# A change to a kernel

A Trainium2 kernel in raw Bass. Each change is traced through the code before it is run; then its result is given, and at the end why.

## The inputs

From the reference program:

~~~python
D_MODEL = 1024
BATCH = 1
SEQ = 512
DEPTH = 2
HEAD_DIM = 64
DSW_GROUPS = ((128, 1), (512, 4), (2048, 16))
DSW_HEADS_PER_GROUP = 4
DSW_HEADS = DSW_HEADS_PER_GROUP * len(DSW_GROUPS)
SB_HEADS = D_MODEL // (4 * HEAD_DIM)
W_A = DSW_HEADS * HEAD_DIM
W_B = SB_HEADS * HEAD_DIM
OUT_A = DSW_HEADS_PER_GROUP * HEAD_DIM
OUT_B = W_B
N_IN = 3 * W_A + 3 * W_B + 2 * D_MODEL
BLOCK = 128
D_FF = 2816
CONV_WIDTH = 3
RMS_EPS = 1e-6
N_MEM = 256
EPS = 1e-6
SC_WIDTH = D_MODEL // 2
SC_GROUPS = 8
CONV_K = 3
POOL_WIDTH = D_MODEL // 2
POOL_WINDOWS = (2, 4, 8, 16)
POOL_GROUP = POOL_WIDTH // len(POOL_WINDOWS)
EVEN_IN = 3 * SC_WIDTH + POOL_WIDTH
EVEN_MIX = SC_WIDTH + POOL_WIDTH
ML_HEADS = 4
ML_HEAD_DIM = 128
ML_WIDTH = ML_HEADS * ML_HEAD_DIM
ML_CHUNK = 64
MLA_HEADS = 8
QK_NOPE = 64
QK_ROPE = 32
V_DIM = 64
Q_LORA = 384
KV_LORA = 256
MLA_WIDTH = MLA_HEADS * V_DIM
Q_BLOCK = 128
ROPE_THETA = 10000.0
ODD_SPLIT = tuple(int(v) for v in np.cumsum(ODD_SIZES)[:-1])
def setup_inputs(seed=0):
    out = dict(first_inputs(seed))
    for name, value in second_inputs(seed + 1).items():
        if name != "x":
            out[name + "_2"] = value
    return out
def setup_inputs(seed=0):
    import zlib
    import numpy as np
    out = dict(_drawn_inputs(seed))
    spreads = {}
    factors = {'b_gate': 8.0,
     'conv_b': 4.266,
     'norm_xattn_g_2': 8.0,
     'mem_norm_g_2': 5.883,
     'od_q_norm_g_2': 8.0,
     'od_kv_norm_g_2': 8.0,
     'od_ml_norm_g_2': 3.228}
    for name, (base, spread) in spreads.items():
        noise = np.random.default_rng([zlib.crc32(name.encode()), seed]).standard_normal(out[name].shape)
        drawn = base * np.exp(spread * noise) if base else spread * noise
        out[name] = __import__('jax').numpy.asarray(drawn.astype(out[name].dtype))
    for name, factor in factors.items():
        out[name] = (out[name] * factor).astype(out[name].dtype)
    return out
~~~

## The kernel

This version passes the check below. Parts that the changes do not touch are left out, as marked.

~~~python
from contextlib import ExitStack
import numpy as np
import concourse.bass as bass
from concourse import mybir
F32 = mybir.dt.float32
F32R = mybir.dt.float32r
I32 = mybir.dt.int32
ALU = mybir.AluOpType
ACT = mybir.ActivationFunctionType
LOG_EXP = "natural_log_exp_and_others"
AX_X = mybir.AxisListType.X
P = 128
S = 512
D = 1024
KT = D // P
# ... lines 16 to 106 left out
def chunk_starts():
    sizes = []
    for l in range(DEPTH):
        sizes += [(f"qk{l}", 8), (f"v{l}", 4), (f"gate{l}", 8), (f"br{l}", 2), (f"wo{l}", 4)]
# ... lines 111 to 126 left out
def block_program(nc, dram, out):
# ... lines 128 to 136 left out
    with ExitStack() as ctx:
# ... lines 138 to 155 left out
        h_hi = sb("h_hi", [P, KT, S], F32R)
        h_lo = sb("h_lo", [P, KT, S], F32R)
        stage = sb("stage", [P, 2, HALF])
        w_hi = sb("w_hi", [P, 2, 2 * HALF], F32R)
        w_lo = sb("w_lo", [P, 2, 2 * HALF], F32R)
        ident = const[:, C_IDENT:C_IDENT + P]
        ones = const[:, C_ONES:C_ONES + P]
        tri = const[:, C_TRI:C_TRI + P]
        later_mask = const[:, C_LATER:C_LATER + P]
        bias = const[:, C_BIAS:].rearrange("p (h n c) -> p h n c", h=SLOTS, n=PLANES)
        with ExitStack() as scope:
            x_tok = sb("x_tok", [P, TT, D], scope=scope)
            rows = sb("rows", [P, len(VEC_ROWS), P], scope=scope)
        with ExitStack() as scope:
            qk_a = sb("qk_a", [P, 12, S], scope=scope)
            qk_b = sb("qk_b", [P, 4, S], scope=scope)
            v_a = sb("v_a", [P, TT, GROUPS * SLOTS // 2, 3, HD], scope=scope)
            v_b = sb("v_b", [P, TT, W_B], scope=scope)
            gate = sb("gate", [P, 2 * KT, S], scope=scope)
            prob = sb("prob", [P, PLANES, S], scope=scope)
            top = sb("top", [P, GROUPS, S], scope=scope)
            top_all = sb("top_all", [P, S], scope=scope)
            row_max = sb("row_max", [P, 16], scope=scope)
        with ExitStack() as scope:
            o_hi = sb("o_hi", [P, 4, S], F32R, scope=scope)
            o_lo = sb("o_lo", [P, 4, S], F32R, scope=scope)
        with ExitStack() as scope:
            hid_hi = sb("hid_hi", [P, 12, S], F32R, scope=scope)
            hid_lo = sb("hid_lo", [P, 12, S], F32R, scope=scope)
            conv = sb("conv", [P, 2, S], scope=scope)
            acted = sb("acted", [P, 2, S], scope=scope)
            hid = sb("hid", [P, 2, S], scope=scope)
            square = sb("square", [P, 2, S], scope=scope)
            normed = sb("normed", [P, 2, S], scope=scope)
            square_sum = sb("square_sum", [P, S], scope=scope)
            side_rstd = sb("side_rstd", [P, S], scope=scope)
        pads = []
        def lay(*items):
            made, at = [], 0
            with ExitStack() as scope:
                for kib, name, shape, dt in items:
                    if kib * 256 > at:
                        pads.append(sb(f"gap{len(pads)}", [P, kib * 256 - at], scope=scope))
                        at = kib * 256
                    made.append(sb(name, [P, *shape], dt, scope=scope))
                    at += int(np.prod(shape))
            return made
        g_c, gated, pooled, y_hi, y, window, pool_w, y_lo = lay(
            (8, "g_c", [4, S], F32), (16, "gated", [4, S], F32),
# ... lines 205 to 210 stand in the diff
            (16, "mem_hi", [KT, N_MEM], F32R), (24, "mem_lo", [KT, N_MEM], F32R),
            (32, "k_x", [4, N_MEM], F32), (36, "v_x", [N_MEM // P, S], F32), (40, "q_x", [4, S], F32),
            (72, "x_prob", [2, 4 * N_MEM], F32), (80, "x_turned", [2, 2 * S], F32),
            (96, "mem_tok", [N_MEM // P, D], F32))
        xo_hi, xo_lo = lay((0, "xo_hi", [4, S], F32R), (8, "xo_lo", [4, S], F32R))
        (cq_hi, cq_lo, ckv_hi, ckv_lo, k_rope, cos, sin, latent, g_i, g_f, g_sum, g_top, g_one, a_col,
         ml_w, ml_sw, ml_diag, ml_0, ml_1, ml_2, ml_3, ml_floor, q_m, k_m, v_ml, sig_o) = lay(
            (0, "cq_hi", [3, S], F32R), (6, "cq_lo", [3, S], F32R), (12, "ckv_hi", [2, S], F32R),
            (16, "ckv_lo", [2, S], F32R), (20, "k_rope", [S], F32), (22, "cos", [S], F32), (24, "sin", [S], F32),
            (26, "latent", [5, S], F32), (36, "g_i", [S], F32), (38, "g_f", [S], F32), (40, "g_sum", [S], F32),
            (42, "g_top", [S], F32), (44, "g_one", [S], F32), (46, "a_col", [16], F32),
            (47, "ml_w", [1280], F32), (52, "ml_sw", [1280], F32), (57, "ml_diag", [S], F32),
            (60, "ml_0", [S], F32), (62, "ml_1", [S], F32), (64, "ml_2", [S], F32), (66, "ml_3", [S], F32),
            (68, "ml_floor", [2, S], F32),
            (72, "q_m", [4, S], F32), (80, "k_m", [4, S], F32), (88, "v_ml", [TT, S], F32),
            (96, "sig_o", [4, S], F32))
        q_h, v_h, m_prob, m_turned, k_h, rotated = lay(
            (26, "q_h", [MLA_HEADS, S], F32), (42, "v_h", [TT, S], F32), (50, "m_prob", [2, 1280], F32),
            (60, "m_turned", [2, 1280], F32), (72, "k_h", [MLA_HEADS, S], F32), (88, "rotated", [MLA_HEADS, S], F32))
        pos, angle, turns, rest, rest_abs = lay(
            (47, "pos", [S], I32), (49, "angle", [S], F32), (51, "turns", [S], F32), (53, "rest", [S], F32),
            (55, "rest_abs", [S], F32))
        RR = slice(NOPE, QK_DIM)
        branch_in = normed
        square_f, sum_f = lay((72, "square_f", [2, S], F32), (76, "sum_f", [S], F32))
        with ExitStack() as scope:
            x_out = sb("x_out", [P, TT, D], scope=scope)
        o_b = v_a[:, :, :, :, :].rearrange("p t a b c -> p (t a b c)")[:, 0:2 * S].rearrange("p (n c) -> p n c", n=2)
        merged = prob
        o_a = qk_a[:, 2:4, :]
        ST = [0, S, 2 * S - P, 3 * S - 3 * P]
        ST_N = [S - P * kb for kb in range(TT)]
        prob_flat = prob[:, :, :].rearrange("p n c -> p (n c)")
        log_ones = (v_a[:, :, :, :, :].rearrange("p t a b c -> p (t a b c)")[:, 2 * S:2 * S + 1280], prob_flat[:, 0:1280])
        log_sig = top[:, :, :].rearrange("p n c -> p (n c)")[:, 0:1280]
        log_stay = qk_a[:, 8:11, :].rearrange("p n c -> p (n c)")[:, 0:1280]
        landed = [sem("part0_landed"), sem("part1_landed")]
        w_hi_done, w_lo_done = sem("w_hi_done"), sem("w_lo_done")
        w_used = sem("w_used")
        m_free = sem("m_free")
        tokens_landed, inputs_landed, bias_landed = sem("tokens_landed"), sem("inputs_landed"), sem("bias_landed")
        turned, turned_out = sem("turned"), sem("turned_out")
        ones_set, consts_set = sem("ones_set"), sem("consts_set")
        square_done, square_added, spread_done, root_done, rstd_done = (
            sem("square_done"), sem("square_added"), sem("spread_done"), sem("root_done"), sem("rstd_done"))
# ... lines 256 to 269 left out
        br_full, br_free, merged_done, mg_hi_done, mg_lo_done = (
            sem("br_full"), sem("br_free"), sem("merged_done"), sem("mg_hi_done"), sem("mg_lo_done"))
# ... lines 272 to 317 left out
        def result(kind, h):
            if kind == "mla":
                lo = (h % 2) * HD
                return h_hi[lo:lo + HD, 4 + h // 2, :], h_lo[lo:lo + HD, 4 + h // 2, :], slice(lo, lo + HD)
# ... lines 322 to 355 left out
        def _(sp):
# ... lines 357 to 402 left out
            for l in range(DEPTH):
# ... lines 404 to 422 left out
                c0 = start[f"wo{l}"][0]
# ... lines 424 to 498 left out
        def _(pe):
# ... lines 500 to 512 left out
            def operand(hi, lo, n=S):
                def at(k):
                    return hi[:, k, 0:n], lo[:, k, 0:n]
                return at
            hidden = operand(hid_hi, hid_lo)
            normal = operand(h_hi, h_lo)
# ... lines 519 to 521 left out
            def two_tiles(c, s, rhs, k, widths=(P, P), n=S):
                chunk_in(c)
                for m in range(2):
                    last = product(M[2 * s + m][0:widths[m], 0:n], weight(s, m, widths[m]), rhs, k)
                last.then_inc(w_used, 1)
# ... lines 527 to 550 left out
            def first_tiles(c, s, rhs, split, n=S, order=range(KT)):
                chunk_in(c)
                for j, k in enumerate(order):
                    pe.wait_ge(split[0], split[1] + j + 1)
                    b_hi, b_lo = rhs(k)
                    for m in range(2):
                        bank = M[2 * s + m][:, 0:n]
                        a_hi, a_lo = weight(s, m)(k)
                        pe.matmul(bank, a_hi, b_hi, start=(j == 0), stop=False)
                        pe.matmul(bank, a_hi, b_lo, start=False, stop=False)
                        last = pe.matmul(bank, a_lo, b_hi, start=False, stop=(j == KT - 1))
                last.then_inc(w_used, 1)
            def normed_tiles(name, n_norm):
                c0, n = start[name]
                first_tiles(c0, 0, normal, tiles_of(n_norm))
                norm(n_norm)
                two_tiles(c0 + 1, 1, normal, KT)
                with pe.Fori(1, n // 2) as i:
                    for s in range(2):
                        two_tiles(i * 2 + (c0 + s), s, normal, KT)
            def feed_forward(l, n_norm):
                for half, (f0, n) in enumerate(HALVES):
# ... lines 573 to 575 left out
                    else:
                        with pe.Fori(0, n // 2) as i:
                            for s in range(2):
                                two_tiles(i * 2 + (c0 + s), s, normal, KT)
# ... lines 580 to 674 left out
            def gate_tile(l, j, m, k0=0, k1=KT):
# ... lines 676 to 678 left out
                last = product(M[2 * (c % 2) + m][:, :], weight(c % 2, m), normal, KT, k0, k1)
# ... lines 680 to 688 left out
                last.then_inc(turned, 1)
            pe.wait_ge(inputs_landed, 16 * INPUTS)
            pe.wait_ge(turned_out, KT - 2)
            for g, (at, n) in enumerate(VEC_ROWS):
                last = pe.transpose(A[1][:, at:at + n], rows[0:n, g, :], ident[0:n, 0:n])
            last.then_inc(turned, 1)
            for l in range(DEPTH):
                if l == 0:
                    pe.wait_ge(turned_out, KT + 1)
                normed_tiles(f"qk{l}", 2 * l)
                c0 = start[f"v{l}"][0]
                token_major(c0, 0, h_hi, h_lo, KT, TT)
                pe.wait_ge(perm_done, (l + 1) * 2 * KT)
                for g in (1, 2):
                    token_major(c0 + g, g % 2, hp_hi, hp_lo, KT, TT)
                token_major(c0 + 3, 1, h_hi, h_lo, KT, TT)
                for h in range(SLOTS):
                    mixture_head(l, h)
                for h in range(SLOTS):
                    stick_head(l, h)
                c0 = start[f"br{l}"][0]
                def branch_product(j, ab):
                    n, m = divmod(j, 4)
                    def branch(k):
                        o = ab * HALF + k * S + m * P
                        return w_hi[:, n, o:o + P], w_lo[:, n, o:o + P]
                    def mixed(k):
                        return o_hi[:, 2 * ab + k, :], o_lo[:, 2 * ab + k, :]
                    return product(M[2 * (j % 2) + ab][:, :], branch, mixed, 2)
                chunk_in(c0)
                pe.wait_ge(o_lo_done, 2 * l + 1)
                for j in range(2):
                    pe.wait_ge(br_free, l * KT + j + 1)
                    if j == 1:
                        pe.wait_ge(m_free, c0 + 2)
                    branch_product(j, 0)
                pe.wait_ge(o_lo_done, 2 * l + 2)
                for j in range(KT):
                    n, m = divmod(j, 4)
                    if j == 4:
                        pe.wait_ge(w_lo_done, 2 * (c0 + n) + 2)
                    if j >= 2:
                        pe.wait_ge(br_free, l * KT + j + 1)
                        branch_product(j, 0)
# ... lines 733 to 743 stand in the diff
                n0 = AT0[kind]
                def score(h):
                    for i in range(TT - 1, 0, -1):
                        scores(h, i, head_banks(h)[i])
                    if h >= 2:
                        pe.wait_ge(at_out, n0 + h - 1)
                    scores(h, 0, head_banks(h)[0]).then_inc(at_scores, 1)
                score(0)
                for h in range(heads):
                    if h + 1 < heads:
                        score(h + 1)
                    bank = head_banks(h)
                    pe.wait_ge(at_norm, n0 + h + 1)
                    for kt in range(key_tiles):
                        for i in range(first_q[kt] // P, TT):
                            last = pe.transpose(bank[kt][:, i * P:(i + 1) * P],
                                                prob_[:, h % 2, at[i] + kt * P:at[i] + (kt + 1) * P], ident)
                    last.then_inc(at_turned, 1)
                    pe.wait_ge(at_back, n0 + h + 1)
                    rows_ = result(kind, h)[2]
                    for kt in range(key_tiles):
                        last = pe.matmul(bank[0][rows_, first_q[kt]:], values(h, kt),
                                         turned_[:, h % 2, turned_at[kt]:turned_at[kt] + S - first_q[kt]],
                                         start=(kt == 0), stop=(kt == key_tiles - 1))
                    last.then_inc(at_pv, 1)
            def memory_beside(l, n):
                if n == 0:
                    pe.wait_ge(mem_landed, 16 * (N_MEM // P) * (l + 1))
                    for k in range(KT):
                        for t in range(N_MEM // P):
                            last = pe.transpose(memory_tile(k)[:, t * P:(t + 1) * P], mem_tok[:, t, k * P:(k + 1) * P],
                                                ident)
                        if k % 2 == 1:
                            last.then_inc(mem_turned, 1)
                if n == 1:
                    pe.wait_ge(mem_lo_done, KT * (l + 1))
                    pe.wait_ge(mem_col, l + 1)
                    for t in range(N_MEM // P):
                        last = pe.transpose(A[0][:, t * P:(t + 1) * P], side_col[:, t:t + 1].broadcast_to([P, P]), ident)
                    last.then_inc(mem_spread, 1)
            def cross_attention(l):
                c0 = start[f"xkv{l}"][0]
                n0 = AT0[f"x{l}"]
                memory = operand(mem_hi, mem_lo, N_MEM)
                for n in range(2):
                    two_tiles(c0 + n, n, memory, KT, n=N_MEM)
# ... lines 790 to 795 left out
                two_tiles(c0, 0, normal, KT)
# ... lines 797 to 816 left out
                attended = operand(xo_hi, xo_lo)
# ... lines 818 to 824 left out
                product(M[2][:, :], weight(1, 0), normal, KT)
# ... lines 826 to 828 left out
                product(M[3][:, :], weight(1, 1), normal, KT).then_inc(w_used, 1)
# ... lines 830 to 855 left out
            for n in range(8):
                if n == 0:
                    first_tiles(c0, 0, normal, tiles_of(MIX[0]))
# ... lines 859 to 861 left out
                else:
                    two_tiles(c0 + n, n % 2, normal, KT)
# ... lines 864 to 871 left out
            mixed = operand(y_hi, y_lo)
            first_tiles(c0, 0, mixed, (ev_y_lo, 0), order=Y_ORDER)
            memory_beside(0, 0)
            for n in range(1, 4):
                two_tiles(c0 + n, n % 2, mixed, KT)
# ... lines 877 to 879 left out
            first_tiles(c0, 0, normal, tiles_of(MIX[1]))
            norm(MIX[1])
            for n in range(1, 4):
                two_tiles(c0 + n, n % 2, normal, KT)
            for n in range(2):
                token_major(c0 + 4 + n, n, h_hi, h_lo, KT, TT)
            for n in range(2):
                two_tiles(c0 + 6 + n, n, normal, KT)
            c0 = start["od_lat"][0]
            for n in range(4):
                two_tiles(c0 + n, n % 2, normal, KT, widths=(P, QK_DIM) if n == 2 else (P, P))
# ... lines 891 to 933 left out
            for n in range(4):
                two_tiles(start["od_uq"][0] + n, n % 2, operand(cq_hi, cq_lo), 3, widths=(QK_DIM, QK_DIM))
            for n in range(4):
                two_tiles(start["od_ukv"][0] + n, n % 2, operand(ckv_hi, ckv_lo), 2)
# ... lines 938 to 957 left out
            for n in range(4):
                two_tiles(start["od_out"][0] + n, n % 2, normal, KT)
# ... lines 960 to 970 left out
        def _(pool):
            for l in range(DEPTH):
                pool.wait_ge(w_used, start[f"qk{l}"][0] + 3)
                for k in range(KT):
                    pool.wait_ge(h_lo_done, split_norm(2 * l) + k + 1)
                    pool.tensor_copy(as_residue(hp_hi[:, k, :], 1), by_residue(h_hi[:, k, :], 1)).then_inc(perm_done, 1)
                    pool.tensor_copy(as_residue(hp_lo[:, k, :], 1), by_residue(h_lo[:, k, :], 1)).then_inc(perm_done, 1)
        @block.scalar
        def _(act):
            def split_hi(c, s, n=HALF):
                act.wait_ge(w_used, c + 1)
                for part in range(2):
                    act.wait_ge(landed[part], c * 16 + 16)
                    act.activation(w_hi[:, s, part * HALF:part * HALF + n], stage[:, part, 0:n], ACT.Copy)\
# ... lines 985 to 997 left out
            def gained_hi(n, k, src=x, hi=h_hi, tokens=S):
                act.activation(hi[:, k, 0:tokens], src[:, k, 0:tokens], ACT.Copy, scale=gain_at(n, k)).then_inc(h_hi_done, 1)
# ... lines 1000 to 1004 left out
            def splits_and_squares(name, n_norm, n_split=None, held=False, beside=None):
                c0, n = start[name]
                per_chunk = KT // n
                n_split = n_norm if n_split is None else n_split
                def chunk(c, s, k):
                    split_hi(c + 2, s)
                    act.wait_ge(m_free, c + 3)
                    for m in range(per_chunk):
                        squared(n_norm, k + m, (s * per_chunk + m) % 2)
                        if n_norm == FINAL:
                            final_squared(k + m, (s * per_chunk + m) % 2)
                        if not held:
                            gained_hi(n_split, k + m)
                chunk(c0, 0, 0)
                if beside is not None:
                    memory_hi(beside)
                chunk(c0 + 1, 1, per_chunk)
                if beside is not None:
                    act.wait_ge(mem_spread, beside + 1)
                    act.activation(side_rstd[:, 0:N_MEM], A[0][:, 0:N_MEM], ACT.Copy).then_inc(mem_row, 1)
                if n > 4:
                    with act.Fori(1, n // 2 - 1) as i:
                        for s in range(2):
                            chunk(i * 2 + (c0 + s), s, i * (2 * per_chunk) + s * per_chunk)
                chunk(c0 + n - 2, 0, KT - 2 * per_chunk)
                chunk(c0 + n - 1, 1, KT - per_chunk)
                for k in range(KT if held else 0):
                    gained_hi(n_split, k)
            def memory_hi(l):
                for k in range(KT):
                    act.wait_ge(mem_turned, KT // 2 * l + k // 2 + 1)
                    act.activation(mem_hi[:, k, :], memory_tile(k), ACT.Copy, scale=col("mem_norm_g_2", l * KT + k))\
# ... lines 1037 to 1065 left out
            def norm(n, hi):
                before = normed_tiles_before(n)
                norm_rows(n, side_rstd)
                for k in range(NORMS[n][0]):
                    act.wait_ge(normed_done, before + k + 1)
                    act.activation(hi[:, k, :], normed[:, k % 2, :], ACT.Copy).then_inc(h_hi_done, 1)
            def feed_forward(l, kind, next_norm):
                for half, (f0, n) in enumerate(HALVES):
                    c0 = start[f"up{l}{half}"][0]
                    u0 = up_counts(l, half)
                    with act.Fori(0, n // 2) as i:
                        for s in range(2):
# ... lines 1078 to 1091 left out
                            act.activation(hid_hi[:, i * 2 + s, :], hid[:, s, :], ACT.Copy).then_inc(hid_hi_done, 1)
                    if half == 0:
                        splits(f"down{l}{half}")
                    elif sum(start[f"down{l}{half}"]) < chunks:
                        act.preload_act_table_set(LOG_EXP)
                        splits_and_squares(f"down{l}{half}", next_norm, MIX[0] if next_norm == FINAL else None)
# ... lines 1098 to 1118 left out
            def mixture_head(l, h):
# ... lines 1120 to 1125 left out
                for g in range(GROUPS):
                    act.activation(nat(top[:, g, :], g), over(A[g][:, :], g), ACT.Copy).then_inc(max_copied, 1)
                if h:
                    gate_split(l, h - 1)
                for plane in range(PLANES):
                    act.wait_ge(turned_plane, PLANES * n + plane + 1)
                    skip = P if plane == 1 else 0
                    act.activation(prob[:, plane, skip:], A[plane][:, skip:], ACT.Copy).then_inc(plane_back, 1)
# ... lines 1134 to 1140 left out
                act.wait_ge(den_step, n + 1)
                act.activation(top[lo:lo + HD, 1, :], top[lo:lo + HD, 1, :], ACT.Exp, scale=-1.0)\
                   .then_inc(den_done, 1)
            def stick_head(l, h):
                n = l * SLOTS + h
                log_one = log_ones[h % 2]
                act.wait_ge(z_done, n + 1)
                if h >= 2:
                    act.wait_ge(st_pv, n - 1)
                for bank, at, width in ((A[0], 0, S), (A[1], S, S - P), (A[2], 2 * S - P, S - P)):
                    act.activation(log_one[:, at:at + width], bank[:, 0:width], ACT.Abs, scale=HD ** -0.5)\
                       .then_inc(st_act, 1)
                act.wait_ge(st_act, 4 * n + 3)
                act.activation(log_one, log_one, ACT.Exp, scale=-1.0).then_inc(st_act, 1)
                act.wait_ge(st_act, 4 * n + 4)
                act.activation(log_one, log_one, ACT.Ln, bias=1.0).then_inc(log_done, 1)
                gate_split(l, SLOTS + h - 1)
                gate_sigmoid(l, SLOTS + h - 1)
                act.wait_ge(st_arg, n + 1)
                act.activation(log_one, log_sig, ACT.Exp).then_inc(st_exp, 1)
            split_hi(0, 0)
            split_hi(1, 1)
            act.preload_act_table_set(LOG_EXP)
            for k in range(KT):
                act.wait_ge(turned_out, k + 1)
                squared(0, k, k % 2)
            act.wait_ge(consts_set, 3)
            for k in range(KT):
                gained_hi(0, k)
            for l in range(DEPTH):
                norm_rows(2 * l)
                norm_columns(2 * l, rstd_col, 2 * TT)
                for stage_name in (f"qk{l}", f"v{l}"):
                    splits(stage_name)
                for h in range(SLOTS):
                    mixture_head(l, h)
                for h in range(SLOTS):
                    stick_head(l, h)
                    if h == 0:
                        act.wait_ge(o_done, (l + 1) * SLOTS)
                        act.activation(o_hi[:, 0:2, :], o_a[:, :, :], ACT.Copy).then_inc(o_hi_done, 1)
                act.wait_ge(a_free, (l + 1) * SLOTS)
                act.activation(o_hi[:, 2:4, :], o_b[:, :, :], ACT.Copy).then_inc(o_hi_done, 1)
                gate_split(l, 2 * SLOTS - 1)
                gate_sigmoid(l, 2 * SLOTS - 1)
# ... lines 1186 to 1195 stand in the diff
            def attend(kind):
                heads, key_tiles, widths, at, turned_at, first_q, prob_, turned_, scale = attention(kind)
                n0 = AT0[kind]
                def exps(h):
                    act.wait_ge(at_max, n0 + h + 1)
                    for i in range(TT):
                        last = act.activation(prob_[:, h % 2, at[i]:at[i] + widths[i]],
                                              head_banks(h)[i][:, 0:widths[i]], ACT.Exp,
                                              bias=neg_max[:, 4 * (h % 2) + i:4 * (h % 2) + i + 1], scale=scale,
                                              accum_out=soft_den[:, 4 * (h % 2) + i:4 * (h % 2) + i + 1])
                    last.then_inc(at_exp, 1)
                exps(0)
                for h in range(heads):
                    act.wait_ge(at_turned, n0 + h + 1)
                    for kt in range(key_tiles):
                        last = act.activation(turned_[:, h % 2, turned_at[kt]:turned_at[kt] + S - first_q[kt]],
                                              head_banks(h)[kt][:, first_q[kt]:], ACT.Copy)
                    last.then_inc(at_back, 1)
                    if h + 1 < heads:
                        exps(h + 1)
                    act.wait_ge(at_pv, n0 + h + 1)
                    hi, _, rows_ = result(kind, h)
                    act.activation(hi, head_banks(h)[0][rows_, :], ACT.Copy).then_inc(at_hi, 1)
            def straight_splits(name):
                c0, n = start[name]
                for c in range(c0, c0 + n):
                    split_after(c, c % 2)
            def cross_attention(l):
                n0 = AT0[f"x{l}"]
                c0 = start[f"xkv{l}"][0]
                split_after(c0, 0)
                split_after(c0 + 1, 1)
                norm_rows(XATTN[l])
                split_after(c0 + 2, 0)
                split_after(c0 + 3, 1)
                c0 = start[f"xq{l}"][0]
                split_after(c0, 0)
                def exps(h):
                    act.wait_ge(at_max, n0 + h + 1)
                    for i in range(TT):
                        j = 4 * (h % 2) + i
                        last = act.activation(x_prob[:, h % 2, i * N_MEM:(i + 1) * N_MEM], cross_scores(h, i), ACT.Exp,
                                              bias=neg_max[:, j:j + 1], scale=P ** -0.5, accum_out=soft_den[:, j:j + 1])
                    last.then_inc(at_exp, 1)
                def back(h):
                    act.wait_ge(at_turned, n0 + h + 1)
                    for kt in range(N_MEM // P):
                        last = act.activation(x_turned[:, h % 2, kt * S:(kt + 1) * S], cross_banks[h][kt][:, :], ACT.Copy)
                    last.then_inc(at_back, 1)
                def attended_hi(h):
                    act.wait_ge(at_pv, n0 + h + 1)
                    act.activation(xo_hi[:, h, :], cross_banks[h][0][:, :], ACT.Copy).then_inc(at_hi, 1)
# ... lines 1248 to 1260 left out
                splits_and_squares(f"xo{l}", FFN[l])
                norm_rows(FFN[l])
                feed_forward(2 + l, "silu", MIX[1] if l == 0 else LAST_NORM)
            def round_y(t):
                act.wait_ge(ev_y, t + 1)
                act.activation(y_hi[:, Y_ORDER[t], :], y[:, t % 2, :], ACT.Copy).then_inc(ev_y_hi, 1)
# ... lines 1267 to 1275 left out
            splits_and_squares("ev_out", XATTN[0], beside=0)
# ... lines 1277 to 1331 left out
            for h in range(ML_HEADS):
# ... lines 1333 to 1347 left out
                act.activation(h_hi[:, h, :], ml_2[:, :], ACT.Copy).then_inc(ml_hi, 1)
# ... lines 1349 to 1351 left out
            act.activation(k_h[RR, :, :], k_rope[RR, :].unsqueeze(1).broadcast_to([ROPE, MLA_HEADS, S]), ACT.Copy)\
# ... lines 1353 to 1355 left out
            splits_and_squares("od_out", XATTN[1], held=True, beside=1)
# ... lines 1357 to 1359 left out
        def _(dve):
            def split_lo(c, s, n=HALF):
                for part in range(2):
                    dve.wait_ge(w_hi_done, c * 2 + (part + 1))
                    dve.tensor_tensor(w_lo[:, s, part * HALF:part * HALF + n], stage[:, part, 0:n],
                                      w_hi[:, s, part * HALF:part * HALF + n].bitcast(F32), ALU.subtract)\
# ... lines 1366 to 1385 left out
            def norm(n, src, hi, lo, gain):
# ... lines 1387 to 1395 left out
                for k in range(kt):
# ... lines 1397 to 1399 left out
                    dve.tensor_tensor(lo[:, k, :], normed[:, k % 2, :], hi[:, k, :].bitcast(F32), ALU.subtract)\
                       .then_inc(h_lo_done, 1)
            def gained_lo(n, k, src=x, hi=h_hi, lo=h_lo, tokens=S):
                dve.wait_ge(h_hi_done, k + (split_norm(n) + 1))
                dve.scalar_tensor_tensor(lo[:, k, 0:tokens], src[:, k, 0:tokens], gain_at(n, k),
                                         hi[:, k, 0:tokens].bitcast(F32), ALU.mult, ALU.subtract).then_inc(h_lo_done, 1)
# ... lines 1406 to 1409 left out
            def memory_lo(l):
                for k in range(KT):
                    dve.wait_ge(mem_hi_done, KT * l + k // 2 * 2 + 2)
                    dve.scalar_tensor_tensor(mem_lo[:, k, :], memory_tile(k), col("mem_norm_g_2", l * KT + k),
                                             mem_hi[:, k, :].bitcast(F32), ALU.mult, ALU.subtract).then_inc(mem_lo_done, 1)
            def add_residual(name, n_norm, n_split=None, held=False, beside=None, banks=None):
                c0, n = start[name]
                per_chunk = KT // n
                n_split = n_norm if n_split is None else n_split
                clear_sum(n_norm)
                if n_norm == FINAL:
                    dve.memset(sum_f[:, :], 0.0).then_inc(final_added, 1)
                def chunk(c, s, k, pair=None):
                    dve.wait_ge(w_used, c + 3)
                    for m in range(per_chunk):
                        bank = pair[m] if pair else M[2 * s + m]
                        added = dve.tensor_tensor(x[:, k + m, :], x[:, k + m, :], bank[:, :], ALU.add)
                    added.then_inc(m_free, 1)
                    split_lo(c + 2, s)
                    for m in range(per_chunk):
                        add_square(n_norm, k + m, (s * per_chunk + m) % 2)
                        if n_norm == FINAL:
                            add_final_square(k + m, (s * per_chunk + m) % 2)
                        if not held:
                            gained_lo(n_split, k + m)
                if banks or beside is not None:
                    for j in range(n):
                        chunk(c0 + j, j % 2, j * per_chunk, banks[j] if banks else None)
                        if j == 0 and beside is not None:
                            memory_lo(beside)
                else:
                    with dve.Fori(0, n // 2) as i:
                        for s in range(2):
                            chunk(i * 2 + (c0 + s), s, i * (2 * per_chunk) + s * per_chunk)
                for k in range(KT if held else 0):
                    gained_lo(n_split, k)
            def feed_forward(l, kind, n_norm, next_norm):
                dve.wait_ge(rstd_done, n_norm + 1)
                for half, (f0, n) in enumerate(HALVES):
                    c0 = start[f"up{l}{half}"][0]
                    u0 = up_counts(l, half)
                    with dve.Fori(0, n // 2) as i:
                        for s in range(2):
# ... lines 1453 to 1473 left out
                            dve.tensor_tensor(hid_lo[:, i * 2 + s, :], hid[:, s, :],
                                              hid_hi[:, i * 2 + s, :].bitcast(F32), ALU.subtract)\
# ... lines 1476 to 1483 left out
                    if half == 1 and c0 + count < chunks:
                        add_residual(f"down{l}{half}", next_norm, MIX[0] if next_norm == FINAL else None)
# ... lines 1486 to 1509 left out
            def mixture_head(l, h):
# ... lines 1511 to 1531 left out
                dve.tensor_tensor(blocks, blocks, row_max[:, :].unsqueeze(2).broadcast_to([P, 16, P]), ALU.subtract)\
# ... lines 1533 to 1541 left out
                dve.tensor_tensor(top[:, :, :], top[:, :, :], top_all[:, :].unsqueeze(1).broadcast_to([P, GROUPS, S]),
                                  ALU.subtract).then_inc(top_shift, 1)
# ... lines 1544 to 1563 left out
            def stick_head(l, h):
# ... lines 1565 to 1576 left out
                dve.tensor_tensor(log_sig, log_sig, log_one, ALU.subtract).then_inc(st_dve, 1)
# ... lines 1578 to 1600 left out
                if h == 0:
                    dve.wait_ge(o_hi_done, 2 * l + 1)
                    dve.tensor_tensor(o_lo[:, 0:2, :], o_a[:, :, :], o_hi[:, 0:2, :].bitcast(F32), ALU.subtract)\
# ... lines 1604 to 1626 left out
            for l in range(DEPTH):
                dve.memset(v_a[:, :, :, 1, :], 1.0).then_inc(ones_set, 1)
                dve.wait_ge(rstd_done, 2 * l + 1)
                c0 = start[f"qk{l}"][0]
                for j in range(8):
                    c = c0 + j
                    dve.wait_ge(w_used, c + 3)
                    for m in range(2):
                        if j < 6:
                            g = j % 3
                            dst = as_residue(qk_a[:, 2 * j + m, :], g)
                        else:
                            g = 0
                            dst = qk_b[:, 2 * (j - 6) + m, :]
                        last = dve.tensor_tensor(dst, by_residue(M[2 * (c % 2) + m][:, :], g), by_residue(rstd[:, :], g),
                                                 ALU.mult)
                    last.then_inc(m_free, 1)
                    split_after(c, c % 2)
                c0 = start[f"v{l}"][0]
                dve.wait_ge(col_done, columns_before(2 * l) + 1)
                for j in range(4):
                    c = c0 + j
                    dve.wait_ge(w_used, c + 3)
                    for b in range(2):
                        src = M[2 * (c % 2) + b][:, :]
                        for t in range(2):
                            token = 2 * b + t
                            values = src[:, t * 2 * P:(t + 1) * 2 * P]
                            if j == GROUPS:
                                last = dve.tensor_scalar(v_b[:, token, :], values, rstd_col[:, token:token + 1], None, ALU.mult)
                                continue
                            at = token + (TT if j else 0)
                            last = dve.tensor_scalar(
                                v_a[:, token, 2 * j:2 * j + 2, 0:3:2, :],
                                values.rearrange("p (a e c) -> p a e c", a=2, e=2), rstd_col[:, at:at + 1], None, ALU.mult)
                    last.then_inc(m_free, 1)
                    split_after(c, c % 2)
                for h in range(SLOTS):
                    mixture_head(l, h)
                mixture_out(l, SLOTS - 1)
                for h in range(SLOTS):
                    stick_head(l, h)
                gate_read(l, 2 * SLOTS - 1)
                stick_out(l, SLOTS - 1)
                dve.wait_ge(o_hi_done, 2 * l + 2)
                dve.tensor_tensor(o_lo[:, 2:4, :], o_b[:, :, :], o_hi[:, 2:4, :].bitcast(F32), ALU.subtract)\
                   .then_inc(o_lo_done, 1)
# ... lines 1674 to 1680 stand in the diff
                    n, m = divmod(j, 4)
                    dve.wait_ge(gate_done, l * 8 + SLOTS + j // 2 + 1)
                    jj = l * KT + j
                    if m < 3:
                        dve.wait_ge(br_full, l * 6 + n * 3 + m + 1)
                    else:
                        dve.wait_ge(w_used, c0 + n + 3)
                    if j >= 2:
                        dve.wait_ge(mg_lo_done, jj - 1)
                    dve.tensor_tensor(merged[:, j % 2, :], gate[:, j, :], M[2 * (j % 2)][:, :], ALU.mult)
                    dve.tensor_tensor(merged[:, 2 + j % 2, :], gate[:, KT + j, :], M[2 * (j % 2) + 1][:, :], ALU.mult)\
                       .then_inc(br_free, 1)
                    dve.wait_ge(br_free, jj + 3)
                    dve.tensor_tensor(merged[:, j % 2, :], merged[:, j % 2, :], merged[:, 2 + j % 2, :], ALU.add)\
                       .then_inc(merged_done, 1)
                    if j:
                        merged_rest(j - 1)
                    if j == KT - 1:
                        merged_rest(j)
# ... lines 1700 to 1706 stand in the diff
            dve.scalar_tensor_tensor(square_f[:, 1, :], A[1][:, :], 1.0 / D, square_f[:, 0, :], ALU.mult, ALU.mult)\
               .then_inc(final_mean, 1)
            dve.wait_ge(final_mix, 1)
            dve.wait_ge(rstd_done, FINAL + 1)
            dve.tensor_tensor(rstd[:, :], square_f[:, 1, :], side_rstd[:, :], ALU.mult).then_inc(rstd_done, 1)
            dve.wait_ge(rstd_done, MIX[0] + 1)
            done = [0]
            def link(instruction):
                done[0] += 1
                instruction.then_inc(chain, 1)
                dve.wait_ge(chain, done[0])
            def read_out(name, c, tiles, by_row=True):
                dve.wait_ge(w_used, c + 3)
                for dst, src, factor in tiles:
                    if factor is None:
                        last = dve.tensor_copy(dst, src)
                    elif by_row:
                        last = dve.tensor_tensor(dst, src, factor, ALU.mult)
                    else:
                        last = dve.tensor_scalar(dst, src, factor, None, ALU.mult)
                last.then_inc(m_free, 1)
                split_after(c, c % 2)
            def attend(kind, beside=None):
                heads, key_tiles, widths, at, turned_at, first_q, prob_, turned_, scale = attention(kind)
                n0 = AT0[kind]
                def maxima(h):
                    col0 = 4 * (h % 2)
                    dve.wait_ge(at_scores, n0 + h + 1)
                    for i in range(TT):
                        last = dve.tensor_reduce(soft_max[:, col0 + i:col0 + i + 1], head_banks(h)[i][:, 0:widths[i]],
                                                 AX_X, ALU.max)
                    last.then_inc(at_reduced, 1)
                    dve.wait_ge(at_reduced, n0 + h + 1)
                    dve.tensor_scalar(neg_max[:, col0:col0 + 4], soft_max[:, col0:col0 + 4], -scale, None, ALU.mult)\
                       .then_inc(at_max, 1)
                maxima(0)
                for h in range(heads):
                    col0 = 4 * (h % 2)
                    dve.wait_ge(at_exp, n0 + h + 1)
                    dve.reciprocal(soft_den[:, col0:col0 + 4], soft_den[:, col0:col0 + 4]).then_inc(at_recip, 1)
                    dve.wait_ge(at_recip, n0 + h + 1)
                    for i in range(TT):
                        part = prob_[:, h % 2, at[i]:at[i] + widths[i]]
                        last = dve.tensor_scalar(part, part, soft_den[:, col0 + i:col0 + i + 1], None, ALU.mult)
                    last.then_inc(at_norm, 1)
# ... lines 1752 to 1757 left out
                    dve.tensor_tensor(lo, head_banks(h)[0][rows_, :], hi.bitcast(F32), ALU.subtract).then_inc(at_out, 1)
            def cross_attention(l):
# ... lines 1760 to 1790 left out
                def attended_lo(h):
                    dve.wait_ge(at_hi, n0 + h + 1)
                    dve.tensor_tensor(xo_lo[:, h, :], cross_banks[h][0][:, :], xo_hi[:, h, :].bitcast(F32), ALU.subtract)\
# ... lines 1794 to 1811 left out
                add_residual(f"xo{l}", FFN[l], banks=xo_banks)
# ... lines 1813 to 1819 left out
            def y_split():
# ... lines 1821 to 1823 left out
                dve.tensor_tensor(y_lo[:, tile, :], y[:, t % 2, :], y_hi[:, tile, :].bitcast(F32), ALU.subtract)\
# ... lines 1825 to 1836 left out
            def pool(g):
# ... lines 1838 to 1846 left out
                dve.scalar_tensor_tensor(pooled[:, g, width:], src[:, width:], 1.0 / width, pooled[:, g, width:],
                                         ALU.mult, ALU.subtract)
                link(dve.tensor_tensor(pooled[:, g, 0:width], head, pooled[:, g, 0:width], ALU.subtract))
# ... lines 1850 to 1881 left out
            add_residual("ev_out", XATTN[0], beside=0)
# ... lines 1883 to 1930 left out
            link(dve.tensor_tensor(g_f[H4, :], g_f[H4, :], g_one[H4, :], ALU.subtract))
            link(dve.memset(g_one[H4, :], 1.0))
            link(dve.tensor_tensor_scan(g_sum[H4, :], g_one[H4, :], g_f[H4, :], 0.0, ALU.mult, ALU.add))
            link(dve.tensor_tensor(g_i[H4, :], g_i[H4, :], g_sum[H4, :], ALU.subtract))
# ... lines 1935 to 1952 left out
            for h in range(ML_HEADS):
# ... lines 1954 to 1966 left out
                dve.tensor_tensor(h_lo[:, h, :], ml_2[:, :], h_hi[:, h, :].bitcast(F32), ALU.subtract).then_inc(ml_out, 1)
# ... lines 1968 to 1996 left out
            add_residual("od_out", XATTN[1], held=True, beside=1)
# ... lines 1998 to 2027 left out
~~~

## The check

Each version is built for the chip and then run in the instruction-level simulator with its race detector on. The run must end, and the outputs must be finite and agree with the reference within bounds. A version can fail by a data race, a semaphore race, a deadlock, NaN or inf, wrong values, a read of memory that it has not written, or a refusal by the build. The simulator fills memory that was never written with NaN and refuses most reads of bytes that still belong to an earlier tile.

## Change 1, to the kernel above

~~~diff
--- before.py
+++ after.py
@@ -205,6 +205,7 @@
             (24, "pooled", [4, S], F32), (32, "y_hi", [KT, S], F32R),
             (48, "y", [2, S], F32), (52, "window", [2, S], F32), (56, "pool_w", [4, P], F32),
             (72, "y_lo", [KT, S], F32R))
+        mg_hi, mg_lo = lay((16, "mg_hi", [KT, S], F32R), (32, "mg_lo", [KT, S], F32R))
         hp_hi, hp_lo = lay((72, "hp_hi", [KT, S], F32R), (88, "hp_lo", [KT, S], F32R))
         mem_square, mem_hi, mem_lo, k_x, v_x, q_x, x_prob, x_turned, mem_tok = lay(
             (8, "mem_square", [N_MEM // P, D], F32),
@@ -733,11 +734,12 @@
                     branch_product(j, 1).then_inc(w_used if m == 3 else br_full, 1)
                 c0 = start[f"wo{l}"][0]
                 pe.wait_ge(br_free, l * KT + KT + 1)
-                first_tiles(c0, 0, normal, (mg_lo_done, KT * l))
-                two_tiles(c0 + 1, 1, normal, KT)
+                merged_tiles = operand(mg_hi, mg_lo)
+                first_tiles(c0, 0, merged_tiles, (mg_lo_done, KT * l))
+                two_tiles(c0 + 1, 1, merged_tiles, KT)
                 with pe.Fori(1, 2) as i:
                     for s in range(2):
-                        two_tiles(i * 2 + (c0 + s), s, normal, KT)
+                        two_tiles(i * 2 + (c0 + s), s, merged_tiles, KT)
                 feed_forward(l, 2 * l + 1)
             def attend(kind, scores, values):
                 heads, key_tiles, widths, at, turned_at, first_q, prob_, turned_, _ = attention(kind)
@@ -1186,10 +1188,10 @@
                 c0 = start[f"br{l}"][0]
                 for j in range(KT):
                     act.wait_ge(merged_done, l * KT + j + 1)
-                    act.activation(h_hi[:, j, :], merged[:, j % 2, :], ACT.Copy).then_inc(mg_hi_done, 1)
+                    act.activation(mg_hi[:, j, :], merged[:, j % 2, :], ACT.Copy).then_inc(mg_hi_done, 1)
                     if j % 4 == 3:
                         split_after(c0 + j // 4, (c0 + j // 4) % 2)
-                splits_and_squares(f"wo{l}", 2 * l + 1, held=True)
+                splits_and_squares(f"wo{l}", 2 * l + 1)
                 norm_rows(2 * l + 1)
                 feed_forward(l, "conv", 2 * l + 2)
             final_norms()
@@ -1674,7 +1676,7 @@
                 gate_split(l, 2 * SLOTS - 1)
                 def merged_rest(j):
                     dve.wait_ge(mg_hi_done, l * KT + j + 1)
-                    dve.tensor_tensor(h_lo[:, j, :], merged[:, j % 2, :], h_hi[:, j, :].bitcast(F32), ALU.subtract)\
+                    dve.tensor_tensor(mg_lo[:, j, :], merged[:, j % 2, :], mg_hi[:, j, :].bitcast(F32), ALU.subtract)\
                        .then_inc(mg_lo_done, 1)
                 c0 = start[f"br{l}"][0]
                 for j in range(KT):
@@ -1700,7 +1702,7 @@
                     if m == 3:
                         pass_banks(c0 + n)
                         split_after(c0 + n, (c0 + n) % 2)
-                add_residual(f"wo{l}", 2 * l + 1, held=True)
+                add_residual(f"wo{l}", 2 * l + 1)
                 feed_forward(l, "conv", 2 * l + 1, 2 * l + 2)
             dve.wait_ge(final_root, 1)
             dve.wait_ge(spread_done, MIX[0] + 1)
~~~

### Trace

1. Hunks in order.
 - Layout: `mg_hi` and `mg_lo` are new, `[KT, S]` F32R, 16 KiB each, at 16..32 KiB and 32..48 KiB of the overlaid area.
 - PE: the `wo` products read `mg_hi`/`mg_lo` instead of `h_hi`/`h_lo`, with the same `mg_lo_done` base `KT * l`.
 - ACT: the merged hi part goes to `mg_hi`, and `splits_and_squares(wo)` loses `held=True`.
 - DVE `merged_rest`: writes `mg_lo` from `merged` and `mg_hi`.
 - DVE `add_residual(wo)` loses `held=True`.

2. Address map, with 2 KiB per tile of 512 fp32.
 - Attention scope: `qk_a` is 12 tiles, 0..24. `qk_b` is 24..32. `v_a` is 4*6*3*64 = 4608 words, 18 KiB, 32..50. `v_b` is 1024 words, 50..54. `gate` is 16 tiles, 54..86. `prob` starts at 86.
 - Output scope: `o_hi` 0..8, `o_lo` 8..16.
 - FFN scope: `hid_hi` 0..24, `hid_lo` 24..48, `conv` 48..52, `acted` 52..56, `hid` 56..60, `square` 60..64, `normed` 64..68, `square_sum` 68..70, `side_rstd` 70..72.
 - In `lay`, the first item pads 16*256 = 4096 words. After `mg_hi`, `at` is 4096 + 4096 = 8192 = 32*256, so no second pad is made. The top is 48 KiB, while `mem_tok` and `sig_o` already reach 104 KiB, so the peak does not grow.

3. Does `mg_hi` overlap the branch operand while PE still reads it? `branch_product` reads `o_hi` and `o_lo`, 0..16. `mg_hi` starts at 16. Weights and `merged` (86 and above) are outside too, and so is `gate` (54..86). Disjoint.

4. Does `mg_hi` overwrite live attention data? It covers `qk_a` tiles 8..11 and all of `qk_b`; `log_stay` is the first 1280 words of `qk_a[:, 8:11]`, 16..21. The first write is ACT at j=0 after `act.wait_ge(merged_done, l * KT + 1)`. That count comes from a DVE add that follows `dve.wait_ge(br_full, l * 6 + 1)`, raised by PE's `branch_product(0, 1)`. PE issues that product after `pe.wait_ge(o_lo_done, 2 * l + 2)`, so after all four stick heads, and the Trainium skill states that matmuls complete in program order. PE's reads of Q, K and the log tiles are therefore over. DVE's uses precede the `o_lo` subtract, and ACT's last `log_sig` exponent feeds the last head's product. Closed by `merged_done`.

5. Does `mg_lo` overwrite `o_b`? `o_b` is `v_a` flat 0..1024, 32..36 KiB, exactly `mg_lo` tiles 0 and 1. ACT reads it into `o_hi[:, 2:4]`, and DVE waits `o_hi_done` 2l+2 before its own read. DVE's read raises `o_lo_done` 2l+2; PE waits for that, then raises `br_full`, which DVE awaits at j=0. `merged_rest(0)` is issued at j=1. Both readers are complete by a semaphore chain, not only by queue order. Tiles 2 and above cover `log_ones[0]` (36..41) and spent values of the mixture, whose PE readers come before `o_lo_done` 2l+2 as well. Closed.

6. Are the merged tiles complete when `wo` reads them? For l=0: ACT writes `mg_hi[:, 0]` and raises `mg_hi_done` to 1; DVE waits 1, writes `mg_lo[:, 0]` and raises `mg_lo_done` to 1. `first_tiles` with j=0 waits `split[1] + j + 1` = 1, j=4 waits 5, j=7 waits 8. For l=1 the base is 8, so 9..16. `two_tiles` for c0+1, c0+2, c0+3 comes after all eight waits. The scratch guard `dve.wait_ge(mg_lo_done, jj - 1)` counts the same events as before. Each byte is written under its new name before PE reads it.

7. What now writes `h_hi` during `wo`? With `held` false, ACT's `chunk(c0, 0, 0)` runs `split_hi(c0+2)`, waits `m_free` c0+3, then for m=0,1 runs `squared` and `gained_hi`. The four calls cover k = 0,1; 2,3; 4,5 (`KT - 2 * per_chunk` = 4); 6,7. `n > 4` is false, so no Fori is built. While chunk c0+1 is still on PE, `h_hi[:, 0]` is overwritten. PE reads `merged_tiles` there, not `normal`, so the change of PE operand removes the conflict that `held` guarded. All three PE calls of the stage were switched: `first_tiles`, `two_tiles(c0 + 1)` and the Fori body.

8. Older readers of the tiles now in `h_hi`/`h_lo`: the QK, token-major and gate products on PE, the Pool permutation, and DVE's `gained_lo`, which reads `h_hi`. The gate products feed `gate_done`, awaited before the merge at j=6 with l*8+8, and chunk c0 of `wo` needs all eight merged tiles. PE waits `perm_done` (l+1)*16 before the permuted V products, so Pool's reads are over. `m_free` c0+3 follows all of it. No live reader remains.

9. The DVE side: Fori(0, 2), s=0,1. Trip 0 has chunk c0 with k=0,1 and c0+1 with k=2,3; trip 1 has k=4..7. After `added` and `split_lo(c + 2)`, each m runs `add_square`, then `gained_lo`, which waits `h_hi_done` at k + split_norm + 1. ACT produces one `h_hi_done` per k in ascending order, so k=0 needs base+1 and k=7 needs base+8. The total is eight, as with the held loop, so later bases do not move.

10. Can the new interleaving deadlock? ACT at k: `squared(k)`, `gained_hi(k)`, `squared(k+1)`. DVE at k: `add_square(k)`, `gained_lo(k)`. ACT's `gained_hi` has no printed wait. If `squared` awaits a reused slot, it needs `square_added` of k-2, which DVE gives before `gained_lo(k-2)`; that in turn needs `gained_hi(k-2)`, issued earlier by ACT. `split_lo(c+2)` needs `w_hi_done`, raised by ACT before it waits `m_free` c+3. PE's next chunk depends on none of the gained tiles. No cycle.

11. `gained_lo` now has a register k for norms 2l+1. `gain_at` is left out; the passing `down` residual reaches the same function through the same Fori when `held` is false. In `x[:, k, ...]` the index is already dynamic in the add. The lo output is F32R, the hi input is bitcast, and all operands are SBUF: legal for VectorE. PE takes `mg_hi` F32R from SBUF into PSUM, also legal.

12. Does anything hit 16..48 while PE reads `mg_*`? During `wo`, ACT writes `square` (60..64) and DVE `square_sum` (68..70); both are above 48. After it, `hid_hi` tile 8 (16..18) and `hid_lo` tile 0 (24..26) overwrite the region. They need `up` products, which PE issues and completes after the last `wo` product. The next layer's `v_a` memset is later still on DVE, past the down residual's `w_used` waits.

13. FFN start: PE's first lines of `feed_forward` are left out. The `tiles_of(n_norm)` counts are unchanged; early increments of `h_lo_done` follow finished writes of `h_lo`, and each includes the matching `h_hi`, so an earlier pass of such a wait still sees complete tiles.

14. Weighing: the riskiest accesses are `mg_lo[:, 0]` over `o_b`, closed by `dve.wait_ge(o_hi_done, 2 * l + 2)` plus the `o_lo_done`/`br_full` chain, and the early `gained_hi` into `h_hi`, closed by every `wo` product reading `merged_tiles`. Counts, space and dtypes agree. What remains is the omitted bodies of the gate and gain helpers. The forecast is that the version passes.

Verdict before the run: it passes the check (chance of passing: 88 in 100).

### Result

The version passed the check. It also gave the right result on a Trainium2 chip.

## Why change 1 passed

A near version failed with a data race:

~~~text
RaceCondition: Single-core race (core 0)
WRITE(hp_hi) without proper synchronization with prior op READ(gate) which is DVE instruction #282, but this WRITE is only synchronized with DVE instructions through #280.
Prior Instruction I-14209 : DVE TensorTensor out=[dt.float32@prob_set+1536:[[2048, 128], [1, 512]]] in=[dt.float32@gate_set+4608:[[8192, 128], [1, 512]], dt.float32@M3_set:[[512, 128], [1, 512]]] op=AluOpType.mult  update:S[br_free]++1
Current Instruction I-11318 : ACT Activation wait:S[merged_done]>=1 out=[dt.float32r@hp_hi_set:[[4096, 128], [1, 512]]] in=[dt.float32@prob_set:[[2048, 128], [1, 512]], 0, 1, 0] func=ActivationFunctionType.Copy  update:S[mg_hi_done]++1
~~~

From that version to this one:

~~~diff
--- before.py
+++ after.py
@@ -206,4 +206,5 @@
             (48, "y", [2, S], F32), (52, "window", [2, S], F32), (56, "pool_w", [4, P], F32),
             (72, "y_lo", [KT, S], F32R))
+        mg_hi, mg_lo = lay((16, "mg_hi", [KT, S], F32R), (32, "mg_lo", [KT, S], F32R))
         hp_hi, hp_lo = lay((72, "hp_hi", [KT, S], F32R), (88, "hp_lo", [KT, S], F32R))
         mem_square, mem_hi, mem_lo, k_x, v_x, q_x, x_prob, x_turned, mem_tok = lay(
@@ -734,5 +735,5 @@
                 c0 = start[f"wo{l}"][0]
                 pe.wait_ge(br_free, l * KT + KT + 1)
-                merged_tiles = operand(hp_hi, hp_lo)
+                merged_tiles = operand(mg_hi, mg_lo)
                 first_tiles(c0, 0, merged_tiles, (mg_lo_done, KT * l))
                 two_tiles(c0 + 1, 1, merged_tiles, KT)
@@ -1188,5 +1189,5 @@
                 for j in range(KT):
                     act.wait_ge(merged_done, l * KT + j + 1)
-                    act.activation(hp_hi[:, j, :], merged[:, j % 2, :], ACT.Copy).then_inc(mg_hi_done, 1)
+                    act.activation(mg_hi[:, j, :], merged[:, j % 2, :], ACT.Copy).then_inc(mg_hi_done, 1)
                     if j % 4 == 3:
                         split_after(c0 + j // 4, (c0 + j // 4) % 2)
@@ -1676,5 +1677,5 @@
                 def merged_rest(j):
                     dve.wait_ge(mg_hi_done, l * KT + j + 1)
-                    dve.tensor_tensor(hp_lo[:, j, :], merged[:, j % 2, :], hp_hi[:, j, :].bitcast(F32), ALU.subtract)\
+                    dve.tensor_tensor(mg_lo[:, j, :], merged[:, j % 2, :], mg_hi[:, j, :].bitcast(F32), ALU.subtract)\
                        .then_inc(mg_lo_done, 1)
                 c0 = start[f"br{l}"][0]
~~~

The easiest place to break is the address of the merged tiles, because `gate`, `merged` and the weights are live while the merge runs. Adding the scope lists (2 KiB per tile) puts `gate` at 54..86 KiB, with `merged = prob` from 86. In the near version the hi tile went to `hp_hi`, laid at 72, which is exactly `gate` tile 9 (54 + 18).

The message agrees. The earlier read is `gate_set+4608`, and 4608 / 512 = 9, so it is `gate[:, KT + j, :]` at j=1 (with `M3_set`, `prob_set+1536`). The ACT write waits `S[merged_done]>=1`, which only proves DVE's j=0 add, so it orders the write through DVE #280. The j=1 read is #282, issued later.

Laying `mg_hi` at 16 and `mg_lo` at 32 puts both in 16..48 KiB, below `gate`. What lived there is finished. The `qk_a`, `qk_b`, `log_ones` and `log_stay` bytes were last used before `o_lo_done` 2l+2. `o_b` (32..36) is read by ACT and DVE before `pe.wait_ge(o_lo_done, 2 * l + 2)`, and `br_full` then gates the j=0 merge.

The rule comes from the message: a write must be synchronized with every earlier read of the same bytes by another engine. The offsets come from the code.

The trace in hindsight. The forecast was right. Step 3, on the map of step 2, decided it: `gate` (54..86) does not meet 16..48. Steps 4 and 5 closed the older tenants. 

Steps 10 and 11 leaned on left-out bodies: the waits of `squared` and the form of `gain_at`. The pass settles, for the checker, that the new interleaving does not deadlock and that `gained_lo` with a loop-valued k builds. The omitted head of `feed_forward` in step 13 is settled likewise. The chip run gave the right result for this version; no chip run of the near version is shown.

To carry over. When an intermediate is moved to a different overlaid buffer, add up the byte range of every buffer still read during that stage, later loop trips included, and, where one meets the new range, check that the wait before each write covers the last read of the bytes it writes.
